# A change to a kernel

A Trainium2 kernel in Tile for eight cores. Each change is traced through the code before it is run; then its result is given, and at the end why.

## The inputs

From the reference program:

~~~python
D_MODEL = 1024
BATCH = 1
SEQ = 1024
DEPTH = 1
N_MIXERS = 3
N_POOL_LAYERS = len(range(0, DEPTH, N_MIXERS))
N_SC_LAYERS = len(range(1, DEPTH, N_MIXERS))
N_CF_LAYERS = len(range(2, DEPTH, N_MIXERS))
POOL_WINDOWS = (2, 4, 8, 16)
N_POOL_GROUPS = len(POOL_WINDOWS)
POOL_GROUP_DIM = D_MODEL // N_POOL_GROUPS
MAX_POOL = max(POOL_WINDOWS)
SHORT_CONV_WIDTH = 3
CONFORMER_KERNEL = 31
N_EXPERTS = 32
TOP_K = 4
EXPERT_DIM = D_MODEL
SWIGLU_LIMIT = 7.0
SWIGLU_ALPHA = 1.702
EXPERT_BLOCK = 128
DEEPNORM_ALPHA = (2.0 * DEPTH) ** 0.25
DEEPNORM_BETA = (8.0 * DEPTH) ** -0.25
LN_EPS = 1e-5
kernel_name = "hybrid_pool_shortconv_conformer_moe_deepnorm"
_drawn_inputs = setup_float32
def setup_float32(seed: int = 0) -> dict:
    key = jax.random.key(0)
    keys = iter(jax.random.split(key, 32))
    def nrm(shape, scale):
        return scale * jax.random.normal(next(keys), shape, jnp.float32)
    d, f = D_MODEL, EXPERT_DIM
    return {
        "x": nrm((BATCH, SEQ, d), 1.0),
        "pool_w": nrm((N_POOL_LAYERS, N_POOL_GROUPS, POOL_GROUP_DIM, POOL_GROUP_DIM),
                      DEEPNORM_BETA * POOL_GROUP_DIM ** -0.5),
        "pool_scale": 1.0 + nrm((N_POOL_LAYERS, d), 0.1),
        "sc_w_in": nrm((N_SC_LAYERS, d, 3 * d), d ** -0.5),
        "sc_conv_w": nrm((N_SC_LAYERS, SHORT_CONV_WIDTH, d), SHORT_CONV_WIDTH ** -0.5),
        "sc_w_out": nrm((N_SC_LAYERS, d, d), DEEPNORM_BETA * d ** -0.5),
        "cf_w_in": nrm((N_CF_LAYERS, d, 2 * d), d ** -0.5),
        "cf_b_in": nrm((N_CF_LAYERS, 2 * d), 0.02),
        "cf_dw_w": nrm((N_CF_LAYERS, CONFORMER_KERNEL, d), CONFORMER_KERNEL ** -0.5),
        "cf_dw_b": nrm((N_CF_LAYERS, d), 0.02),
        "cf_ln_g": 1.0 + nrm((N_CF_LAYERS, d), 0.02),
        "cf_ln_b": nrm((N_CF_LAYERS, d), 0.02),
        "cf_w_out": nrm((N_CF_LAYERS, d, d), DEEPNORM_BETA * d ** -0.5),
        "cf_b_out": nrm((N_CF_LAYERS, d), 0.02),
        "mix_ln_g": 1.0 + nrm((DEPTH, d), 0.02),
        "mix_ln_b": nrm((DEPTH, d), 0.02),
        "router_w": nrm((DEPTH, d, N_EXPERTS), d ** -0.5),
        "router_b": nrm((DEPTH, N_EXPERTS), 0.01),
        "moe_w_gu": nrm((DEPTH, N_EXPERTS, d, 2 * f), d ** -0.5),
        "moe_b_gu": nrm((DEPTH, N_EXPERTS, 2 * f), 0.02),
        "moe_w_dn": nrm((DEPTH, N_EXPERTS, f, d), DEEPNORM_BETA * f ** -0.5),
        "moe_b_dn": nrm((DEPTH, N_EXPERTS, d), 0.02),
        "ffn_ln_g": 1.0 + nrm((DEPTH, d), 0.02),
        "ffn_ln_b": nrm((DEPTH, d), 0.02),
    }
def setup_float32(seed=0):
    import zlib
    import numpy as np
    out = dict(_drawn_inputs(seed))
    spreads = {}
    factors = {'router_b': 3.529,
     'moe_b_gu': 8.0,
     'moe_b_dn': 6.427,
     'ffn_ln_g': 2.813,
     'ffn_ln_b': 2.909}
    for name, (base, spread) in spreads.items():
        noise = np.random.default_rng([zlib.crc32(name.encode()), seed]).standard_normal(out[name].shape)
        drawn = base * np.exp(spread * noise) if base else spread * noise
        out[name] = jnp.asarray(drawn.astype(out[name].dtype))
    for name, factor in factors.items():
        out[name] = (out[name] * factor).astype(out[name].dtype)
    return out
def setup_inputs():
    return {k: jnp.asarray(v).astype(jnp.bfloat16) for k, v in setup_float32(0).items()}
~~~

## The kernel

This version passes the check below.

~~~python
import numpy as np
import ml_dtypes
import concourse.bass as bass
from concourse import mybir
BF = mybir.dt.bfloat16
F32 = mybir.dt.float32
I32 = mybir.dt.int32
U32 = mybir.dt.uint32
A = mybir.AluOpType
ACT = mybir.ActivationFunctionType
AX = mybir.AxisListType
ALPHA = 2.0 ** 0.25
EPS = 1e-5 / (ALPHA * ALPHA)
W = 192
GROUPS = [list(range(8))]
def input_shard_spec():
    ax = ("core_a", "core_b", "hbm")
    return {
        "moe_w_gu": (None, ax, None, None),
        "moe_b_gu": (None, ax, None),
        "moe_w_dn": (None, ax, None, None),
    }
def _band_table():
    t = np.zeros((8, 128, 2, 4, 128), np.float32)
    s = np.arange(128)[:, None]
    q = np.arange(128)[None, :]
    for r in range(8):
        for g, w in enumerate((2, 4, 8, 16)):
            cnt = np.minimum(r * 128 + q + 1, w).astype(np.float32)
            own = ((q - s >= 0) & (q - s < w)) / cnt - (q == s)
            t[r, :, 0, g] = own
            if r:
                d = q + 128 - s
                t[r, :, 1, g] = ((d >= 0) & (d < w)) / cnt
    return t.reshape(8, 128, 1024).astype(ml_dtypes.bfloat16)
def _consts():
    i = np.arange(128)
    c = np.zeros((128, 320), np.float32)
    c[:, :128] = np.eye(128)
    c[:, 128:256] = i[:, None] < i[None, :]
    c[:, 256:288] = np.arange(32)[None]
    c[:, 288:320] = np.arange(1, 33)[None]
    return c.astype(ml_dtypes.bfloat16)
def kernel(tc, ins, outs):
    nc = tc.nc
    out = outs[0]
    V, S, P, T, Y = nc.vector, nc.scalar, nc.gpsimd, nc.tensor, nc.sync
    x = ins["x"][0]
    band = nc.inline_tensor(_band_table(), name="band")
    cst = nc.inline_tensor(_consts(), name="cst")
    pid = Y.partition_id()
    with (
        tc.sbuf_pool(name="per", bufs=1) as per,
        tc.sbuf_pool(name="wts", bufs=5) as wts,
        tc.sbuf_pool(name="act", bufs=2) as act,
        tc.psum_pool(name="ps", bufs=2) as ps,
    ):
        early_cm = tc.sbuf_pool(name="early", bufs=1)
        early = early_cm.__enter__()
        def bank(tag, shape, dt=F32):
            return ps.tile(shape, dt, name=tag + "_t", tag=tag)
        xall = per.tile([128, 8, 1024], BF, name="xall")
        posl = per.tile([128, 8, 4], BF, name="posl")
        recv = [per.tile([128, 8, 32, 8], BF, name=f"recv{e}") for e in range(4)]
        xo = early.tile([128, 1024], BF, name="xo")
        halo = early.tile([128, 1024], BF, name="halo")
        bt = early.tile([128, 2, 4, 128], BF, name="bt")
        con = per.tile([128, 320], BF, name="con")
        wp = early.tile([128, 4, 2, 256], BF, name="wp")
        scb = early.tile([128, 1024], BF, name="scb")
        V.memset(halo[:], 0)
        Y.dma_start(out=xo[:], in_=x[bass.ds(pid * 128, 128), :])
        Y.dma_start(out=bt[:], in_=band[bass.ds(pid, 1)].rearrange("o p (a g t) -> (o p) a g t", a=2, g=4))
        hoff = ((pid + 7) % 8) * 128 + 112
        Y.dma_start(out=halo[112:128, :], in_=x[bass.ds(hoff, 16), :])
        S.dma_start(out=con[:], in_=cst[:, :])
        S.dma_start(out=wp[:], in_=ins["pool_w"][0].rearrange("g (k p) e -> p g k e", p=128))
        S.dma_start(out=scb[:], in_=ins["pool_scale"][0].partition_broadcast(128))
        ident = con[:, 0:128]
        tri = con[:, 128:256]
        iota0 = con[:, 256:288]
        iota1 = con[:, 288:320]
        wr = early.tile([128, 8, 32], BF, name="wr")
        gcol = early.tile([128, 8], BF, name="gcol")
        bcol = early.tile([128, 8], BF, name="bcol")
        rbb = per.tile([128, 32], BF, name="rbb")
        mg = early.tile([128, 1024], BF, name="mg")
        mb = early.tile([128, 1024], BF, name="mb")
        fg = per.tile([128, 1024], BF, name="fg")
        fb = per.tile([128, 1024], BF, name="fb")
        bdn = per.tile([32, 1024], BF, name="bdn")
        bgu = per.tile([32, 256], BF, name="bgu")
        def bc(name):
            return ins[name][0].partition_broadcast(128)
        P.dma_start(out=wr[:], in_=ins["router_w"][0].rearrange("(k p) e -> p k e", p=128))
        P.dma_start(out=gcol[:], in_=ins["mix_ln_g"][0].rearrange("(k p) -> p k", p=128), allow_slow_non_contiguous=True)
        P.dma_start(out=bcol[:], in_=ins["mix_ln_b"][0].rearrange("(k p) -> p k", p=128), allow_slow_non_contiguous=True)
        P.dma_start(out=rbb[:], in_=bc("router_b"))
        P.dma_start(out=mg[:], in_=bc("mix_ln_g"))
        P.dma_start(out=mb[:], in_=bc("mix_ln_b"))
        P.dma_start(out=bgu[:], in_=ins["moe_b_gu"][0].rearrange("e (f c) -> (e f) c", c=256))
        P.dma_start(out=bdn[:], in_=ins["moe_b_dn"][0])
        P.dma_start(out=fg[:], in_=bc("ffn_ln_g"))
        P.dma_start(out=fb[:], in_=bc("ffn_ln_b"))
        wgu, wdn = [], []
        for e in range(4):
            row = []
            for h in range(2):
                w = wts.tile([128, 8, 1024], BF, name="wch", tag="w")
                Y.dma_start(
                    out=w[:],
                    in_=ins["moe_w_gu"][0, e].rearrange("(k p) f -> p k f", p=128)[:, :, h * 1024:(h + 1) * 1024],
                )
                row.append(w)
            wgu.append(row)
            w = wts.tile([128, 8, 1024], BF, name="wch", tag="w")
            Y.dma_start(out=w[:], in_=ins["moe_w_dn"][0, e].rearrange("(k p) f -> p k f", p=128))
            wdn.append(w)
        epst = per.tile([128, 1], F32, name="epst")
        V.memset(epst[:], EPS)
        dum = per.tile([128, 1], F32, name="dum")
        def preload(f):
            S.activation(dum[:], epst[:], f)
        preload(ACT.Sqrt)
        onesf = early.tile([128, 128], F32, name="onesf")
        V.memset(onesf[:], 1.0)
        ones1 = per.tile([128, 1], BF, name="ones1")
        V.memset(ones1[:], 1.0)
        zer = per.tile([128, 32], BF, name="zer")
        V.memset(zer[:], 0.0)
        gw = early.tile([128, 8, 32], F32, name="gw")
        bw = early.tile([128, 8, 32], F32, name="bw")
        wc = early.tile([128, 8, 32], F32, name="wc")
        biasr = per.tile([128, 32], F32, name="biasr")
        V.tensor_tensor(gw[:], wr[:], gcol[:].unsqueeze(2).to_broadcast([128, 8, 32]), A.mult)
        V.tensor_tensor(bw[:], wr[:], bcol[:].unsqueeze(2).to_broadcast([128, 8, 32]), A.mult)
        gps = bank("gu", [128, 2, 32])
        for k in range(8):
            T.matmul(gps[:, 0, :], lhsT=onesf[:], rhs=gw[:, k, :], start=k == 0, stop=k == 7)
        for k in range(8):
            T.matmul(gps[:, 1, :], lhsT=onesf[:], rhs=bw[:, k, :], start=k == 0, stop=k == 7)
        V.scalar_tensor_tensor(wc[:], gps[:, 0, :].unsqueeze(1).to_broadcast([128, 8, 32]), -1.0 / 1024, gw[:], A.mult, A.add)
        V.tensor_tensor(biasr[:], gps[:, 1, :], rbb[:], A.add)
        bps = bank("gu", [128, 2, 32], BF)
        for u in range(2):
            T.transpose(bps[:, u, :], bgu[:].rearrange("a (c u) -> a u c", u=2)[:, u, :], ident[:32, :32])
        bg = per.tile([128, 32], F32, name="bg")
        bu1 = per.tile([128, 32], F32, name="bu1")
        V.tensor_copy(bg[:], bps[:, 0, :])
        V.tensor_scalar(bu1[:], bps[:, 1, :], 1.0, 1.0 / 1.702, A.add, A.mult)
        dT = early.tile([128, 8, 128], BF, name="dT")
        for h in range(2):
            dps = bank("y", [128, 4, 128])
            for j in range(4):
                i = 4 * h + j
                T.matmul(dps[:, j, :], lhsT=xo[:, i * 128:(i + 1) * 128], rhs=bt[:, 0, i // 2, :], start=True, stop=False)
                T.matmul(dps[:, j, :], lhsT=halo[:, i * 128:(i + 1) * 128], rhs=bt[:, 1, i // 2, :], start=False, stop=True)
            if h == 0:
                S.copy(dT[:, 0:4, :], dps[:])
            else:
                V.tensor_copy(dT[:, 4:8, :], dps[:])
        wps = early.tile([128, 4, 2, 256], BF, name="wps")
        for k in range(2):
            V.scalar_tensor_tensor(
                wps[:, :, k, :], wp[:, :, k, :], 1.0 / ALPHA, scb[:].rearrange("p (g e) -> p g e", g=4), A.mult, A.mult)
        zps = []
        for h in range(2):
            z = bank("acc", [128, 512])
            T.matmul(z[:], lhsT=ident, rhs=xo[:, h * 512:(h + 1) * 512], start=True, stop=False, skip_group_check=True)
            for gg in range(2):
                g = 2 * h + gg
                for k in range(2):
                    T.matmul(z[:, gg * 256:(gg + 1) * 256], lhsT=dT[:, 2 * g + k, :], rhs=wps[:, g, k, :],
                             start=False, stop=gg == 1 and k == 1, skip_group_check=True)
            zps.append(z)
        zT = early.tile([128, 8, 128], F32, name="zT")
        for h in range(2):
            zt = bank("disp", [128, 4, 128])
            for j in range(4):
                i = 4 * h + j
                g, eo = i // 2, (i % 2) * 128
                T.matmul(zt[:, j, :], lhsT=xo[:, i * 128:(i + 1) * 128], rhs=ident, start=True, stop=False)
                for k in range(2):
                    T.matmul(zt[:, j, :], lhsT=wps[:, g, k, eo:eo + 128], rhs=dT[:, 2 * g + k, :], start=False, stop=k == 1)
            S.copy(zT[:, 4 * h:4 * h + 4, :], zt[:])
        lps = bank("gu", [128, 32])
        for i in range(8):
            T.matmul(lps[:], lhsT=zT[:, i, :], rhs=wc[:, i, :], start=i == 0, stop=i == 7)
        def ln_stats(banks, pre):
            st = per.tile([128, 2, 6], F32, name=pre + "st")
            mv = per.tile([128, 2], F32, name=pre + "mv")
            rstd = per.tile([128, 1], F32, name=pre + "rstd")
            nmr = per.tile([128, 1], F32, name=pre + "nmr")
            for h in range(2):
                V.bn_stats(st[:, h, :], banks[h][:])
            V.bn_aggr(mv[:], st[:])
            S.activation(rstd[:], mv[:, 1:2], ACT.Sqrt, bias=epst[:, 0:1])
            V.reciprocal(rstd[:], rstd[:])
            V.scalar_tensor_tensor(nmr[:], mv[:, 0:1], -1.0, rstd[:], A.mult, A.mult)
            return rstd, nmr
        rstd, nmr = ln_stats(zps, "a")
        lg = per.tile([128, 32], F32, name="lg")
        V.scalar_tensor_tensor(lg[:], lps[:], rstd[:, 0:1], biasr[:], A.mult, A.add)
        m8 = per.tile([128, 8], F32, name="m8")
        i8 = per.tile([128, 8], U32, name="i8")
        idf = per.tile([128, 4], F32, name="idf")
        eq = per.tile([128, 4, 32], BF, name="eq")
        mask = per.tile([128, 32], BF, name="mask")
        V.max(m8[:], lg[:])
        V.max_index(i8[:], m8[:], lg[:])
        V.tensor_copy(idf[:], i8[:, 0:4])
        V.tensor_tensor(eq[:], iota0.unsqueeze(1).to_broadcast([128, 4, 32]), idf[:].unsqueeze(2).to_broadcast([128, 4, 32]), A.is_equal)
        with nc.allow_low_precision("0/1 sums"):
            V.tensor_reduce(mask[:], eq[:].rearrange("p k e -> p e k"), AX.X, A.add)
        pps = bank("gu", [128, 32])
        T.matmul(pps[:], lhsT=tri, rhs=mask[:], start=True, stop=True)
        pos1 = per.tile([128, 32], BF, name="pos1")
        V.scalar_tensor_tensor(pos1[:], pps[:], 1.0, mask[:], A.add, A.mult)
        xh = early.tile([128, 1024], BF, name="xh")
        xm = per.tile([128, 1024], BF, name="xm")
        for h in range(2):
            sl = slice(h * 512, (h + 1) * 512)
            S.activation(xh[:, sl], zps[h][:], ACT.Identity, bias=nmr[:, 0:1], scale=rstd[:, 0:1])
            V.tensor_tensor(xh[:, sl], xh[:, sl], mg[:, sl], A.mult)
            V.tensor_tensor(xm[:, sl], xh[:, sl], mb[:, sl], A.add)
        def cores(out_t, in_ap, **kw):
            with tc.collective(replica_groups=GROUPS, shared_outs=[out_t[:]], sems=1) as cc:
                n = cc.remote_dma_broadcast_einops(out_t[:], in_ap, remote_sem=cc.sems[0], **kw)
                cc.wait_inc(cc.sems[0], n, acquire=[out_t[:]])
        cores(posl, pos1[:], rearrange="R p (S e) -> S p R e")
        cores(xall, xm[:], repeat="R p f -> S p R f")
        nm = per.tile([128, 1], F32, name="nm")
        ex = per.tile([128, 4], F32, name="ex")
        sm = per.tile([128, 1], F32, name="sm")
        gq = early.tile([128, 4, 32], F32, name="gq")
        gate = per.tile([128, 32], F32, name="gate")
        gateb = per.tile([128, 32], BF, name="gateb")
        V.tensor_scalar(nm[:], m8[:, 0:1], -1.0, None, A.mult)
        S.activation(ex[:], m8[:, 0:4], ACT.Exp, bias=nm[:, 0:1], accum_out=sm[:])
        V.reciprocal(sm[:], sm[:])
        V.tensor_scalar(ex[:], ex[:], sm[:, 0:1], 1.0 / ALPHA, A.mult, A.mult)
        V.tensor_tensor(gq[:], eq[:], ex[:].unsqueeze(2).to_broadcast([128, 4, 32]), A.mult)
        V.tensor_reduce(gate[:], gq[:].rearrange("p k e -> p e k"), AX.X, A.add)
        V.tensor_copy(gateb[:], gate[:])
        preload(ACT.Silu)
        early_cm.__exit__(None, None, None)
        late_cm = tc.sbuf_pool(name="late", bufs=1, reuse_waits="tile")
        late = late_cm.__enter__()
        zall = late.tile([128, 8, 1024], BF, name="zall")
        mk = per.tile([128, 8, 4], BF, name="mk")
        V.tensor_scalar(mk[:], posl[:], 0.0, None, A.is_gt)
        ops = bank("gu", [1, 8, 4])
        T.matmul(ops[:], lhsT=ones1[:], rhs=zer[:].rearrange("p (a b) -> p a b", a=8), start=True, stop=False, skip_group_check=True)
        for c in range(7):
            T.matmul(ops[:, c + 1:8, :], lhsT=ones1[:], rhs=mk[:, c:c + 1, :].to_broadcast([128, 7 - c, 4]),
                     start=False, stop=c == 6, skip_group_check=True)
        offi = per.tile([1, 4, 8], I32, name="offi")
        V.tensor_scalar(offi[:], ops[:].rearrange("o c e -> o e c"), float(W - 32), None, A.min)
        both = (mybir.EngineType.DVE, mybir.EngineType.Activation)
        sdisp = per.tile([128, 4, 8, 32], BF, name="sdisp")
        for e in range(4):
            V.tensor_tensor(sdisp[:, e], posl[:, :, e:e + 1].to_broadcast([128, 8, 32]),
                            iota1.unsqueeze(1).to_broadcast([128, 8, 32]), A.is_equal)
        selT = per.tile([128, 4, 2, 128], BF, name="selT")
        def make_sel(e):
            r = act.tile([128, 8, 32], BF, name="rsel")
            ge = gateb[:].rearrange("p (s e) -> p s e", e=4)[:, :, e:e + 1].to_broadcast([128, 8, 32])
            pe = pos1[:].rearrange("p (s e) -> p s e", e=4)[:, :, e:e + 1].to_broadcast([128, 8, 32])
            V.tensor_tensor(r[:], pe, iota1.unsqueeze(1).to_broadcast([128, 8, 32]), A.is_equal)
            V.tensor_tensor(r[:], r[:], ge, A.mult)
            tp = bank("disp", [128, 2, 128], BF)
            for h in range(2):
                T.transpose(tp[:, h, :], r[:, 4 * h:4 * h + 4, :].rearrange("p s j -> p (s j)"), ident)
            V.tensor_copy(selT[:, e], tp[:])
        acc = []
        def open_acc():
            gt = bank("disp", [32, 128], BF)
            T.transpose(gt[:], gateb[:], ident)
            gts = per.tile([32, 128], BF, name="gts")
            V.tensor_copy(gts[:], gt[:])
            for h in range(2):
                a = bank("acc", [128, 512])
                T.matmul(a[:], lhsT=ident, rhs=xm[:, h * 512:(h + 1) * 512], start=True, stop=False)
                T.matmul(a[:], lhsT=gts[:], rhs=bdn[:, h * 512:(h + 1) * 512], start=False, stop=False)
                acc.append(a)
        def combine(e):
            for h in range(2):
                tp = bank("disp", [128, 8, 128], BF)
                for d in range(8):
                    T.transpose(tp[:, d, :], recv[e][:, 4 * h:4 * h + 4, :, d].rearrange("p s j -> p (s j)"), ident)
                ys = act.tile([128, 8, 128], BF, name="ys")
                S.copy(ys[:, 0:4, :], tp[:, 0:4, :])
                V.tensor_copy(ys[:, 4:8, :], tp[:, 4:8, :])
                for q in range(2):
                    T.matmul(acc[q][:], lhsT=selT[:, e, h, :], rhs=ys[:, 4 * q:4 * q + 4, :].rearrange("p a b -> p (a b)"),
                             start=False, stop=e == 3 and h == 1)
        for e in range(4):
            _, offs = nc.values_load_multi_w_load_instructions(
                offi[0:1, e, :], engines=both, min_val=0, max_val=W - 32,
                skip_runtime_bounds_check_because="clamped to W - 32 when written; sums of counts are >= 0")
            xa = [act.tile([128, 4, W], BF, name=f"xa{q}") for q in range(2)]
            P.memset(xa[0][:], 0)
            P.memset(xa[1][:], 0)
            for c2 in range(4):
                dp = bank("disp", [128, 2, 8, 32])
                for cc in range(2):
                    for d in range(8):
                        T.matmul(dp[:, cc, d, :], lhsT=xall[:, 2 * c2 + cc, d * 128:(d + 1) * 128],
                                 rhs=sdisp[:, e, 2 * c2 + cc, :], start=True, stop=True)
                for cc in range(2):
                    o = offs[2 * c2 + cc]
                    V.tensor_copy(xa[0][:, :, bass.ds(o, 32)], dp[:, cc, 0:4, :])
                    S.copy(xa[1][:, :, bass.ds(o, 32)], dp[:, cc, 4:8, :])
            gm = act.tile([128, 8, W], BF, name="gm")
            um = act.tile([128, 8, W], BF, name="um")
            sg = act.tile([128, 8, W], BF, name="sg")
            for f in range(8):
                gp = bank("gu", [128, 2, 256])
                wv = wgu[e][f // 4][:].rearrange("p k (f u) -> p k u f", u=2)
                fo = (f % 4) * 128
                for u in range(2):
                    for k in range(8):
                        T.matmul(gp[:, u, 0:W], lhsT=wv[:, k, u, fo:fo + 128], rhs=xa[k // 4][:, k % 4, :],
                                 start=k == 0, stop=k == 7)
                col = e * 8 + f
                V.tensor_scalar(gm[:, f, :], gp[:, 0, 0:W], bg[:, col:col + 1], 7.0, A.add, A.min)
                S.activation(um[:, f, :], gp[:, 1, 0:W], ACT.Identity, bias=bu1[:, col:col + 1], scale=1.0 / 1.702)
                if f % 4 == 3:
                    q = slice(f - 3, f + 1)
                    S.activation(sg[:, q], gm[:, q], ACT.Silu, scale=1.702)
                    V.tensor_scalar(um[:, q], um[:, q], -6.0 / 1.702, 8.0 / 1.702, A.max, A.min)
                    V.tensor_tensor(gm[:, q], sg[:, q], um[:, q], A.mult)
            if e == 3:
                preload(ACT.Sqrt)
            yS = act.tile([128, 8, 32, 8], BF, name="yS")
            for d2 in range(4):
                yp = bank("y", [128, 2, 256])
                for dd in range(2):
                    d = 2 * d2 + dd
                    for f in range(8):
                        T.matmul(yp[:, dd, 0:W], lhsT=wdn[e][:, f, d * 128:(d + 1) * 128], rhs=gm[:, f, :],
                                 start=f == 0, stop=f == 7)
                for c in range(8):
                    src = yp[:, :, bass.ds(offs[c], 32)]
                    if c % 2 == 0:
                        V.tensor_copy(yS[:, c, :, 2 * d2:2 * d2 + 2].rearrange("p j d -> p d j"), src)
                    else:
                        S.copy(yS[:, c, :, 2 * d2:2 * d2 + 2].rearrange("p j d -> p d j"), src)
            cores(recv[e], yS[:], rearrange="R p S j d -> S p R j d")
            make_sel(e)
            if e == 0:
                open_acc()
        for e in range(4):
            combine(e)
        rs2, nm2 = ln_stats(acc, "b")
        zo = per.tile([128, 1024], BF, name="zo")
        for h in range(2):
            sl = slice(h * 512, (h + 1) * 512)
            S.activation(zo[:, sl], acc[h][:], ACT.Identity, bias=nm2[:, 0:1], scale=rs2[:, 0:1])
            V.tensor_tensor(zo[:, sl], zo[:, sl], fg[:, sl], A.mult)
            V.tensor_tensor(zo[:, sl], zo[:, sl], fb[:, sl], A.add)
        cores(zall, zo[:], repeat="R p f -> S p R f")
        Y.dma_start(out=out[0].rearrange("(r p) f -> p r f", p=128), in_=zall[:])
        late_cm.__exit__(None, None, None)
~~~

## The check

Each version is built for the chip and then run in the instruction-level simulator with its race detector on. The run must end, and the outputs must be finite and agree with the reference within bounds. A version can fail by a data race, a semaphore race, a deadlock, NaN or inf, wrong values, a read of memory that it has not written, or a refusal by the build. The simulator fills memory that was never written with NaN and refuses most reads of bytes that still belong to an earlier tile. Tile gives a tile its slot at its first write; tiles of one tag take their slots in the order in which the code first writes them, while other ready work may be reordered; a deadlock over slots is found when the kernel is built.

## Change 1, to the kernel above

~~~diff
--- before.py
+++ after.py
@@ -11,7 +11,7 @@
 AX = mybir.AxisListType
 ALPHA = 2.0 ** 0.25
 EPS = 1e-5 / (ALPHA * ALPHA)
-W = 192
+W = 256
 GROUPS = [list(range(8))]
 def input_shard_spec():
     ax = ("core_a", "core_b", "hbm")
@@ -48,10 +48,11 @@
     x = ins["x"][0]
     band = nc.inline_tensor(_band_table(), name="band")
     cst = nc.inline_tensor(_consts(), name="cst")
+    selt = nc.inline_tensor(np.repeat(np.eye(6), 128, axis=1).astype(ml_dtypes.bfloat16), name="selt")
     pid = Y.partition_id()
     with (
         tc.sbuf_pool(name="per", bufs=1) as per,
-        tc.sbuf_pool(name="wts", bufs=5) as wts,
+        tc.sbuf_pool(name="wts", bufs=17) as wts,
         tc.sbuf_pool(name="act", bufs=2) as act,
         tc.psum_pool(name="ps", bufs=2) as ps,
     ):
@@ -62,85 +63,102 @@
         xall = per.tile([128, 8, 1024], BF, name="xall")
         posl = per.tile([128, 8, 4], BF, name="posl")
         recv = [per.tile([128, 8, 32, 8], BF, name=f"recv{e}") for e in range(4)]
+        hid = [[per.tile([128, 8, W], BF, name=f"hid{i}{j}") for j in range(3)] for i in range(2)]
+        for i in range(2):
+            for j in range(1, 3):
+                P.memset(hid[i][j][:], 0)
+        for i in range(2):
+            yz = bank("y", [128, 2, W])
+            V.memset(yz[:], 0)
         xo = early.tile([128, 1024], BF, name="xo")
         halo = early.tile([128, 1024], BF, name="halo")
         bt = early.tile([128, 2, 4, 128], BF, name="bt")
         con = per.tile([128, 320], BF, name="con")
         wp = early.tile([128, 4, 2, 256], BF, name="wp")
-        scb = early.tile([128, 1024], BF, name="scb")
+        wr = early.tile([128, 8, 32], BF, name="wr")
+        rows = per.tile([6, 1024], BF, name="rows")
+        selr = per.tile([6, 6, 128], BF, name="selr")
+        bdn = per.tile([32, 1024], BF, name="bdn")
+        bgu = per.tile([32, 256], BF, name="bgu")
         V.memset(halo[:], 0)
         Y.dma_start(out=xo[:], in_=x[bass.ds(pid * 128, 128), :])
         Y.dma_start(out=bt[:], in_=band[bass.ds(pid, 1)].rearrange("o p (a g t) -> (o p) a g t", a=2, g=4))
         hoff = ((pid + 7) % 8) * 128 + 112
         Y.dma_start(out=halo[112:128, :], in_=x[bass.ds(hoff, 16), :])
+        def row(i, name, n=1024):
+            S.dma_start(out=rows[i:i + 1, 0:n], in_=ins[name][0:1, :])
+        V.memset(rows[:], 0)
         S.dma_start(out=con[:], in_=cst[:, :])
+        S.dma_start(out=selr[:], in_=selt[:, :].rearrange("p (i t) -> p i t", i=6))
+        row(0, "pool_scale")
         S.dma_start(out=wp[:], in_=ins["pool_w"][0].rearrange("g (k p) e -> p g k e", p=128))
-        S.dma_start(out=scb[:], in_=ins["pool_scale"][0].partition_broadcast(128))
+        S.dma_start(out=wr[:], in_=ins["router_w"][0].rearrange("(k p) e -> p k e", p=128))
+        row(1, "mix_ln_g")
+        row(2, "mix_ln_b")
+        row(3, "router_b", 32)
+        S.dma_start(out=bgu[:], in_=ins["moe_b_gu"][0].rearrange("e (f c) -> (e f) c", c=256))
+        S.dma_start(out=bdn[:], in_=ins["moe_b_dn"][0])
+        row(4, "ffn_ln_g")
+        row(5, "ffn_ln_b")
         ident = con[:, 0:128]
         tri = con[:, 128:256]
         iota0 = con[:, 256:288]
         iota1 = con[:, 288:320]
-        wr = early.tile([128, 8, 32], BF, name="wr")
-        gcol = early.tile([128, 8], BF, name="gcol")
-        bcol = early.tile([128, 8], BF, name="bcol")
-        rbb = per.tile([128, 32], BF, name="rbb")
         mg = early.tile([128, 1024], BF, name="mg")
         mb = early.tile([128, 1024], BF, name="mb")
         fg = per.tile([128, 1024], BF, name="fg")
         fb = per.tile([128, 1024], BF, name="fb")
-        bdn = per.tile([32, 1024], BF, name="bdn")
-        bgu = per.tile([32, 256], BF, name="bgu")
-        def bc(name):
-            return ins[name][0].partition_broadcast(128)
-        P.dma_start(out=wr[:], in_=ins["router_w"][0].rearrange("(k p) e -> p k e", p=128))
-        P.dma_start(out=gcol[:], in_=ins["mix_ln_g"][0].rearrange("(k p) -> p k", p=128), allow_slow_non_contiguous=True)
-        P.dma_start(out=bcol[:], in_=ins["mix_ln_b"][0].rearrange("(k p) -> p k", p=128), allow_slow_non_contiguous=True)
-        P.dma_start(out=rbb[:], in_=bc("router_b"))
-        P.dma_start(out=mg[:], in_=bc("mix_ln_g"))
-        P.dma_start(out=mb[:], in_=bc("mix_ln_b"))
-        P.dma_start(out=bgu[:], in_=ins["moe_b_gu"][0].rearrange("e (f c) -> (e f) c", c=256))
-        P.dma_start(out=bdn[:], in_=ins["moe_b_dn"][0])
-        P.dma_start(out=fg[:], in_=bc("ffn_ln_g"))
-        P.dma_start(out=fb[:], in_=bc("ffn_ln_b"))
         wgu, wdn = [], []
         for e in range(4):
-            row = []
-            for h in range(2):
-                w = wts.tile([128, 8, 1024], BF, name="wch", tag="w")
-                Y.dma_start(
-                    out=w[:],
-                    in_=ins["moe_w_gu"][0, e].rearrange("(k p) f -> p k f", p=128)[:, :, h * 1024:(h + 1) * 1024],
-                )
-                row.append(w)
-            wgu.append(row)
-            w = wts.tile([128, 8, 1024], BF, name="wch", tag="w")
-            Y.dma_start(out=w[:], in_=ins["moe_w_dn"][0, e].rearrange("(k p) f -> p k f", p=128))
-            wdn.append(w)
+            for row_, name in ((wgu, "moe_w_gu"), (wdn, "moe_w_dn")):
+                src = ins[name][0, e].rearrange("(k p) f -> p k f", p=128)
+                pcs = []
+                for q in range(src.shape[2] // 256):
+                    w = wts.tile([128, 8, 256], BF, name="wch", tag="w")
+                    Y.dma_start(out=w[:], in_=src[:, :, q * 256:(q + 1) * 256])
+                    pcs.append(w)
+                row_.append(pcs)
         epst = per.tile([128, 1], F32, name="epst")
         V.memset(epst[:], EPS)
         dum = per.tile([128, 1], F32, name="dum")
-        def preload(f):
-            S.activation(dum[:], epst[:], f)
-        preload(ACT.Sqrt)
+        def preload(f, after):
+            S.activation(dum[:], after, f)
+        preload(ACT.Sqrt, epst[:])
         onesf = early.tile([128, 128], F32, name="onesf")
         V.memset(onesf[:], 1.0)
         ones1 = per.tile([128, 1], BF, name="ones1")
         V.memset(ones1[:], 1.0)
-        zer = per.tile([128, 32], BF, name="zer")
+        zer = per.tile([128, 36], BF, name="zer")
         V.memset(zer[:], 0.0)
+        def bcast(i, dst, tag="disp"):
+            for h in range(2):
+                bp = bank(tag, [128, 512])
+                T.matmul(bp[:], lhsT=selr[:, i, :], rhs=rows[:, h * 512:(h + 1) * 512], start=True, stop=True)
+                S.copy(dst[:, h * 512:(h + 1) * 512], bp[:])
+        wps = early.tile([128, 4, 2, 256], BF, name="wps")
+        for h in range(2):
+            bp = bank("disp", [128, 2, 256])
+            T.matmul(bp[:], lhsT=selr[:, 0, :], rhs=rows[:, h * 512:(h + 1) * 512], start=True, stop=True)
+            for k in range(2):
+                V.scalar_tensor_tensor(wps[:, 2 * h:2 * h + 2, k, :], wp[:, 2 * h:2 * h + 2, k, :], 1.0 / ALPHA, bp[:], A.mult, A.mult)
+        cps = bank("gu", [128, 2, 8])
+        for j in range(2):
+            for k in range(8):
+                T.matmul(cps[:, j, k:k + 1], lhsT=rows[:, k * 128:(k + 1) * 128], rhs=selr[:, 1 + j, 0:1], start=True, stop=True)
         gw = early.tile([128, 8, 32], F32, name="gw")
         bw = early.tile([128, 8, 32], F32, name="bw")
         wc = early.tile([128, 8, 32], F32, name="wc")
         biasr = per.tile([128, 32], F32, name="biasr")
-        V.tensor_tensor(gw[:], wr[:], gcol[:].unsqueeze(2).to_broadcast([128, 8, 32]), A.mult)
-        V.tensor_tensor(bw[:], wr[:], bcol[:].unsqueeze(2).to_broadcast([128, 8, 32]), A.mult)
+        V.tensor_tensor(gw[:], wr[:], cps[:, 0, :].unsqueeze(2).to_broadcast([128, 8, 32]), A.mult)
+        V.tensor_tensor(bw[:], wr[:], cps[:, 1, :].unsqueeze(2).to_broadcast([128, 8, 32]), A.mult)
         gps = bank("gu", [128, 2, 32])
         for k in range(8):
             T.matmul(gps[:, 0, :], lhsT=onesf[:], rhs=gw[:, k, :], start=k == 0, stop=k == 7)
         for k in range(8):
-            T.matmul(gps[:, 1, :], lhsT=onesf[:], rhs=bw[:, k, :], start=k == 0, stop=k == 7)
+            T.matmul(gps[:, 1, :], lhsT=onesf[:], rhs=bw[:, k, :], start=k == 0, stop=False)
+        T.matmul(gps[:, 1, :], lhsT=selr[:, 3, :], rhs=rows[:, 0:32], start=False, stop=True)
         V.scalar_tensor_tensor(wc[:], gps[:, 0, :].unsqueeze(1).to_broadcast([128, 8, 32]), -1.0 / 1024, gw[:], A.mult, A.add)
-        V.tensor_tensor(biasr[:], gps[:, 1, :], rbb[:], A.add)
+        V.tensor_copy(biasr[:], gps[:, 1, :])
         bps = bank("gu", [128, 2, 32], BF)
         for u in range(2):
             T.transpose(bps[:, u, :], bgu[:].rearrange("a (c u) -> a u c", u=2)[:, u, :], ident[:32, :32])
@@ -159,10 +177,6 @@
                 S.copy(dT[:, 0:4, :], dps[:])
             else:
                 V.tensor_copy(dT[:, 4:8, :], dps[:])
-        wps = early.tile([128, 4, 2, 256], BF, name="wps")
-        for k in range(2):
-            V.scalar_tensor_tensor(
-                wps[:, :, k, :], wp[:, :, k, :], 1.0 / ALPHA, scb[:].rearrange("p (g e) -> p g e", g=4), A.mult, A.mult)
         zps = []
         for h in range(2):
             z = bank("acc", [128, 512])
@@ -198,6 +212,8 @@
             V.reciprocal(rstd[:], rstd[:])
             V.scalar_tensor_tensor(nmr[:], mv[:, 0:1], -1.0, rstd[:], A.mult, A.mult)
             return rstd, nmr
+        bcast(1, mg)
+        bcast(2, mb)
         rstd, nmr = ln_stats(zps, "a")
         lg = per.tile([128, 32], F32, name="lg")
         V.scalar_tensor_tensor(lg[:], lps[:], rstd[:, 0:1], biasr[:], A.mult, A.add)
@@ -227,8 +243,11 @@
             with tc.collective(replica_groups=GROUPS, shared_outs=[out_t[:]], sems=1) as cc:
                 n = cc.remote_dma_broadcast_einops(out_t[:], in_ap, remote_sem=cc.sems[0], **kw)
                 cc.wait_inc(cc.sems[0], n, acquire=[out_t[:]])
-        cores(posl, pos1[:], rearrange="R p (S e) -> S p R e")
-        cores(xall, xm[:], repeat="R p f -> S p R f")
+        with tc.collective(replica_groups=GROUPS, shared_outs=[posl[:], xall[:]], sems=2) as cc:
+            n = cc.remote_dma_broadcast_einops(posl[:], pos1[:], remote_sem=cc.sems[0], rearrange="R p (S e) -> S p R e")
+            n2 = cc.remote_dma_broadcast_einops(xall[:], xm[:], remote_sem=cc.sems[1], repeat="R p f -> S p R f")
+            cc.wait_inc(cc.sems[0], n, acquire=[posl[:]])
+            cc.wait_inc(cc.sems[1], n2, acquire=[xall[:]])
         nm = per.tile([128, 1], F32, name="nm")
         ex = per.tile([128, 4], F32, name="ex")
         sm = per.tile([128, 1], F32, name="sm")
@@ -242,21 +261,24 @@
         V.tensor_tensor(gq[:], eq[:], ex[:].unsqueeze(2).to_broadcast([128, 4, 32]), A.mult)
         V.tensor_reduce(gate[:], gq[:].rearrange("p k e -> p e k"), AX.X, A.add)
         V.tensor_copy(gateb[:], gate[:])
-        preload(ACT.Silu)
+        preload(ACT.Silu, sm[:])
         early_cm.__exit__(None, None, None)
         late_cm = tc.sbuf_pool(name="late", bufs=1, reuse_waits="tile")
         late = late_cm.__enter__()
         zall = late.tile([128, 8, 1024], BF, name="zall")
         mk = per.tile([128, 8, 4], BF, name="mk")
         V.tensor_scalar(mk[:], posl[:], 0.0, None, A.is_gt)
-        ops = bank("gu", [1, 8, 4])
-        T.matmul(ops[:], lhsT=ones1[:], rhs=zer[:].rearrange("p (a b) -> p a b", a=8), start=True, stop=False, skip_group_check=True)
-        for c in range(7):
-            T.matmul(ops[:, c + 1:8, :], lhsT=ones1[:], rhs=mk[:, c:c + 1, :].to_broadcast([128, 7 - c, 4]),
-                     start=False, stop=c == 6, skip_group_check=True)
-        offi = per.tile([1, 4, 8], I32, name="offi")
-        V.tensor_scalar(offi[:], ops[:].rearrange("o c e -> o e c"), float(W - 32), None, A.min)
+        V.scalar_tensor_tensor(mk[:], posl[:], 32.0, mk[:], A.is_le, A.mult)
+        ops = bank("gu", [1, 9, 4])
+        T.matmul(ops[:], lhsT=ones1[:], rhs=zer[:].rearrange("p (a b) -> p a b", b=4), start=True, stop=False, skip_group_check=True)
+        for c in range(8):
+            T.matmul(ops[:, c + 1:9, :], lhsT=ones1[:], rhs=mk[:, c:c + 1, :].to_broadcast([128, 8 - c, 4]),
+                     start=False, stop=c == 7, skip_group_check=True)
+        offi = per.tile([1, 4, 9], I32, name="offi")
+        V.tensor_copy(offi[:], ops[:].rearrange("o c e -> o e c"))
+        V.tensor_scalar(offi[:, :, 8:9], offi[:, :, 8:9], 1.0, None, A.max)
         both = (mybir.EngineType.DVE, mybir.EngineType.Activation)
+        trio = both + (mybir.EngineType.PE,)
         sdisp = per.tile([128, 4, 8, 32], BF, name="sdisp")
         for e in range(4):
             V.tensor_tensor(sdisp[:, e], posl[:, :, e:e + 1].to_broadcast([128, 8, 32]),
@@ -294,13 +316,25 @@
                 for q in range(2):
                     T.matmul(acc[q][:], lhsT=selT[:, e, h, :], rhs=ys[:, 4 * q:4 * q + 4, :].rearrange("p a b -> p (a b)"),
                              start=False, stop=e == 3 and h == 1)
-        for e in range(4):
+        def load_offsets(e):
             _, offs = nc.values_load_multi_w_load_instructions(
-                offi[0:1, e, :], engines=both, min_val=0, max_val=W - 32,
-                skip_runtime_bounds_check_because="clamped to W - 32 when written; sums of counts are >= 0")
+                offi[0:1, e, 0:8], engines=both, min_val=0, max_val=W - 32,
+                skip_runtime_bounds_check_because="a sum of at most 7 cell counts, each at most 32")
+            _, (n,) = nc.values_load_multi_w_load_instructions(
+                offi[0:1, e, 8:9], engines=trio, min_val=1, max_val=W,
+                skip_runtime_bounds_check_because="a sum of 8 cell counts, each at most 32, and at least 1")
+            one = [(1, n), (1, 1), (1, 1), (1, 1)]
+            four = [(1, n), (W, 4), (1, 1), (1, 1)]
+            i = 2 * (e % 2)
+            regs = {}
+            T.move_shape([T.shape_register(i)], [one])
+            for eng in (V, S):
+                eng.move_shape([eng.shape_register(i), eng.shape_register(i + 1)], [one, four])
+            for eng in (T, V, S):
+                regs[eng] = (eng.shape_register(i), eng.shape_register(i + 1))
+            return offs, regs
+        def dispatch(e, offs):
             xa = [act.tile([128, 4, W], BF, name=f"xa{q}") for q in range(2)]
-            P.memset(xa[0][:], 0)
-            P.memset(xa[1][:], 0)
             for c2 in range(4):
                 dp = bank("disp", [128, 2, 8, 32])
                 for cc in range(2):
@@ -311,47 +345,57 @@
                     o = offs[2 * c2 + cc]
                     V.tensor_copy(xa[0][:, :, bass.ds(o, 32)], dp[:, cc, 0:4, :])
                     S.copy(xa[1][:, :, bass.ds(o, 32)], dp[:, cc, 4:8, :])
-            gm = act.tile([128, 8, W], BF, name="gm")
-            um = act.tile([128, 8, W], BF, name="um")
-            sg = act.tile([128, 8, W], BF, name="sg")
+            return xa
+        for e in range(4):
+            make_sel(e)
+        open_acc()
+        offs, regs = load_offsets(0)
+        xa = dispatch(0, offs)
+        for e in range(4):
+            p1, v1, v4, s1, s4 = regs[T][0], *regs[V], *regs[S]
+            gm, um, sg = hid[e % 2]
             for f in range(8):
-                gp = bank("gu", [128, 2, 256])
-                wv = wgu[e][f // 4][:].rearrange("p k (f u) -> p k u f", u=2)
-                fo = (f % 4) * 128
+                gp = bank("gu", [128, 2, W])
+                wv = wgu[e][f][:].rearrange("p k (f u) -> p k u f", u=2)
                 for u in range(2):
                     for k in range(8):
-                        T.matmul(gp[:, u, 0:W], lhsT=wv[:, k, u, fo:fo + 128], rhs=xa[k // 4][:, k % 4, :],
-                                 start=k == 0, stop=k == 7)
+                        T.matmul(gp[:, u, :].shape_from_register(p1), lhsT=wv[:, k, u, :],
+                                 rhs=xa[k // 4][:, k % 4, :].shape_from_register(p1), start=k == 0, stop=k == 7)
                 col = e * 8 + f
-                V.tensor_scalar(gm[:, f, :], gp[:, 0, 0:W], bg[:, col:col + 1], 7.0, A.add, A.min)
-                S.activation(um[:, f, :], gp[:, 1, 0:W], ACT.Identity, bias=bu1[:, col:col + 1], scale=1.0 / 1.702)
+                V.tensor_scalar(gm[:, f, :].shape_from_register(v1), gp[:, 0, :].shape_from_register(v1), bg[:, col:col + 1], 7.0, A.add, A.min)
+                S.activation(um[:, f, :].shape_from_register(s1), gp[:, 1, :].shape_from_register(s1), ACT.Identity,
+                             bias=bu1[:, col:col + 1], scale=1.0 / 1.702)
                 if f % 4 == 3:
                     q = slice(f - 3, f + 1)
-                    S.activation(sg[:, q], gm[:, q], ACT.Silu, scale=1.702)
-                    V.tensor_scalar(um[:, q], um[:, q], -6.0 / 1.702, 8.0 / 1.702, A.max, A.min)
+                    S.activation(sg[:, q].shape_from_register(s4), gm[:, q].shape_from_register(s4), ACT.Silu, scale=1.702)
+                    V.tensor_scalar(um[:, q].shape_from_register(v4), um[:, q].shape_from_register(v4), -6.0 / 1.702, 8.0 / 1.702, A.max, A.min)
                     V.tensor_tensor(gm[:, q], sg[:, q], um[:, q], A.mult)
-            if e == 3:
-                preload(ACT.Sqrt)
+            cur = offs
+            if e < 3:
+                offs, regs = load_offsets(e + 1)
+                xa = dispatch(e + 1, offs)
+            else:
+                preload(ACT.Sqrt, sg[:, 7, 0:1])
+            if e:
+                combine(e - 1)
             yS = act.tile([128, 8, 32, 8], BF, name="yS")
             for d2 in range(4):
-                yp = bank("y", [128, 2, 256])
+                yp = bank("y", [128, 2, W])
                 for dd in range(2):
                     d = 2 * d2 + dd
                     for f in range(8):
-                        T.matmul(yp[:, dd, 0:W], lhsT=wdn[e][:, f, d * 128:(d + 1) * 128], rhs=gm[:, f, :],
-                                 start=f == 0, stop=f == 7)
+                        T.matmul(yp[:, dd, :].shape_from_register(p1), lhsT=wdn[e][d2][:, f, dd * 128:(dd + 1) * 128],
+                                 rhs=gm[:, f, :].shape_from_register(p1), start=f == 0, stop=f == 7)
                 for c in range(8):
-                    src = yp[:, :, bass.ds(offs[c], 32)]
+                    src = yp[:, :, bass.ds(cur[c], 32)]
                     if c % 2 == 0:
                         V.tensor_copy(yS[:, c, :, 2 * d2:2 * d2 + 2].rearrange("p j d -> p d j"), src)
                     else:
                         S.copy(yS[:, c, :, 2 * d2:2 * d2 + 2].rearrange("p j d -> p d j"), src)
             cores(recv[e], yS[:], rearrange="R p S j d -> S p R j d")
-            make_sel(e)
-            if e == 0:
-                open_acc()
-        for e in range(4):
-            combine(e)
+        combine(3)
+        bcast(4, fg, "gu")
+        bcast(5, fb, "gu")
         rs2, nm2 = ln_stats(acc, "b")
         zo = per.tile([128, 1024], BF, name="zo")
         for h in range(2):
~~~

### Trace

1. The hunks, in the diff's order.
- `W` goes from 192 to 256. This touches the `xa` tiles and the hidden tiles.
- `selt` is a new constant of shape [6, 768]. `wts` goes from 5 to 17 buffers.
- Six persistent `hid` tiles are added, four of them memset by GpSimd, along with two `yz` tiles on PSUM tag "y", memset by VectorE.
- Broadcast DMAs become rows in `rows` on the scalar queue, spread by matmul with `selr`. `scb`, `gcol`, `bcol` and `rbb` disappear.
- Weights load in 256-column pieces, 12 per expert.
- `wps`, `gw`, `bw`, `biasr`, `mg` and `mb` now come from PSUM tiles on tags "disp" and "gu". `preload` takes its input.
- The `posl` and `xall` broadcasts share one collective with two semaphores.
- `mk` drops positions above 32; `ops` and `offi` gain a ninth entry, the total n.
- `load_offsets` fills shape registers. `dispatch` loses the `xa` memsets.
- The gate/up and down matmuls and most elementwise work run over n columns. `combine` moves into the loop, and `fg`, `fb` are filled at the end.

2. SBUF space per partition. `wts`: 17 * 4096 = 69632. `act`: 2 * (512 + 2048 + 2048 + 2048 + 4096) = 21504. `per`: `xall` 16384, `recv` 16384, `hid` 24576, and about 21000 for the rest. `early` is about 31200, above `late`'s 16384. The sum is near 201000 bytes, under the roughly 208 KiB (212992 bytes) the Trainium skill leaves usable on its SBUF page. The margin exceeds 5 KiB. PSUM: four tags of two buffers at one bank each, and `[128, 2, W]` fp32 is exactly 2 KiB, so eight banks hold.

3. Constants and rows. `np.repeat(np.eye(6), 128, axis=1)` gives entry (p, 128i + t) = 1 where p == i, so `selr[:, i, :]` as `lhsT` copies row i to 128 partitions. `V.memset(rows[:], 0)` precedes every `row(...)`, and Tile orders the overlap; row 3 fills 32 columns and `rows[:, 0:32]` reads those. `cps[:, j, k:k+1]` takes `rows[:, k*128:(k+1)*128]` transposed, selecting row 1 + j, which equals the old `gcol` and `bcol` layout. Each VectorE operation has one PSUM input (`cps` with `wr`, `bp` with `wp`). The router bias enters as the last matmul of the `gps[:, 1]` group. Values agree.

4. Weight slots. Tile 17 of the sequence is `wgu[1][5]`; it takes slot 0 after the f = 0 matmuls of expert 0. Middle: expert 0's down pieces sit in slots 8 to 11. The load order equals the consumption order: eight gate/up, then four down. The last, piece 47, waits for piece 30. `wgu[e][f]` covers 128 interleaved pairs, as `fo` did, and `wdn[e][d2][:, f, dd*128:...]` is column block 2*d2 + dd. No cycle appears.

5. Offsets. A cell has at most 32 counted rows after `A.is_le`, so off[7] is at most 224 = W - 32 and n at most 256. `ops[:, c+1:9, :]` has 8 - c rows, matching the broadcast, with c = 7 writing only row 8. `zer` grew to 36 = 9 * 4. n is raised to at least 1. These fit the stated bounds.

6. Are unwritten `xa` columns read without the memsets? Writes cover off[c] to off[c] + 32 and off[c+1] is at most off[c] + 32, so the union is 0 to off[7] + 32, which is at least n. The read is `xa[k // 4][:, k % 4, :].shape_from_register(p1)`, n columns. That closes it.

7. Hidden tiles. `V.tensor_tensor(gm[:, q], sg[:, q], um[:, q], A.mult)` reads all 256 columns. For e = 0 and 1, columns past n hold the memset zeros; for e = 2 and 3 they hold finite values of the same tiles. `hid` is persistent, so its bytes never change owner. `gm` past n is read only after this write, if at all. Closed by `P.memset(hid[i][j][:], 0)`.

8. Shape registers. `one` is (1, n); `four` is (1, n), (W, 4), which matches `[128, 4, W]`. Parity e % 2 keeps e's pair alive while e + 1 is loaded; the pair is rewritten in iteration e + 1, after e's down matmuls in program order. Whether the builder orders register rewrites under rescheduling is not printed.

9. Collectives. Each broadcast has its own semaphore with its own `wait_inc`, so increments do not mix. In-loop `combine(e - 1)` reads `recv[e-1]` after its acquire; each `recv` is written once. `make_sel` uses `gateb` and `pos1`, ready beforehand. The "acc" banks open after `zps` is drained, before `combine(0)`.

10. The "y" banks. First writers: `yz` twice (the memsets), then `dps` twice, each filling all 512 columns, then the `yp` tiles. A `yp` writes `yp[:, dd, :].shape_from_register(p1)`: columns 0 to n - 1 of each half. It is then read with `src = yp[:, :, bass.ds(cur[c], 32)]`, a fixed width of 32. For c = 7 the read ends at off[7] + 32, while n = off[7] + count[7].
With 128 tokens choosing 4 of 32 experts, a cell averages 16 rows. Example: counts of 16 give off[7] = 112, n = 128; the read covers 112 to 143, and 128 to 143 were not written by this `yp`. In the passing code the matmul wrote `yp[:, dd, 0:W]` with offsets capped at W - 32, so every read column was written.

11. Does `yz` cover this? Its memset puts zeros in the two slots, but `dps` overwrites both banks and the slots pass to `yp`. For e = 0, d2 = 0 the columns past n hold `dps` values; for d2 = 2 they still do, because the slot's previous `yp` wrote the same n columns. Numerically this is harmless: the values are finite, and the surplus j rows meet zero rows of `selT`. Neither NaN nor wrong output follows.
By ownership, though, those bytes were last written by an earlier tile, and the check refuses most reads of bytes that still belong to one. The memset belongs to `yz`, not to `yp`. The remaining doubt is whether a register-shaped write is credited over its full static extent `yp[:, dd, :]`, which the printed lines do not say.

12. Tail. `preload(ACT.Sqrt, sg[:, 7, 0:1])` reads a column written since n is at least 1. `bcast(4, fg, "gu")` and `bcast(5, fb, "gu")` precede the final multiplies, on banks free after the last `gp`. Both close.

13. Weighing. Arithmetic, offsets, slots, collectives and space hold. The one fault that stands is the 32-wide read of `yp` past n, met first in expert 0's down projection at c = 7 on nearly any data and on every schedule. The forecast is a refused read of another tile's bytes; a pass remains possible if register-shaped writes claim the whole slice, since the stale values are finite and unused.

Verdict before the run: it reads memory that it has not written, or goes out of bounds (chance of passing: 46 in 100).

### Result

The version read memory that it had not written, or went out of bounds.

~~~text
concourse.bass_interp.WorkerFailure: Worker process crashed during simulation: 1 (exit code 1), 2 (exit code 1), 3 (exit code 1), 4 (exit code 1), 5 (exit code 1), 6 (exit code 1), 7 (exit code 1), 8 (exit code 1)
Worker 1 raised RuntimeError: Attempt to read data for psum tensor y_t_941 (id: 44) accessed memory that's potentially conflicting with
- y_t_338 (line 62, id: 9)
(The other workers' errors are in this exception's `raised`, and on stderr.)
~~~

## Trying a fix

Steps 10 and 11 found it: y_t_941 is a `yp`, y_t_338 an earlier tile of tag "y". If ids count `bank` calls from one, 44 is the first `yp`, 9 the second `dps`. The two zeroed tiles must themselves receive every down projection; `dps` moves to "disp".

~~~diff
--- before.py
+++ after.py
@@ -68,7 +68,7 @@
             for j in range(1, 3):
                 P.memset(hid[i][j][:], 0)
+        yz = [bank("y", [128, 2, W]) for i in range(2)]
         for i in range(2):
-            yz = bank("y", [128, 2, W])
-            V.memset(yz[:], 0)
+            V.memset(yz[i][:], 0)
         xo = early.tile([128, 1024], BF, name="xo")
         halo = early.tile([128, 1024], BF, name="halo")
@@ -169,5 +169,5 @@
         dT = early.tile([128, 8, 128], BF, name="dT")
         for h in range(2):
-            dps = bank("y", [128, 4, 128])
+            dps = bank("disp", [128, 4, 128])
             for j in range(4):
                 i = 4 * h + j
@@ -381,5 +381,5 @@
             yS = act.tile([128, 8, 32, 8], BF, name="yS")
             for d2 in range(4):
-                yp = bank("y", [128, 2, W])
+                yp = yz[d2 % 2]
                 for dd in range(2):
                     d = 2 * d2 + dd
~~~

Every column read past n now belongs to the same tile, holding its zeros or finite values of an earlier expert, and `selT` has zero rows for them. Tag "y" keeps two banks and is never rotated. On "disp", `dps` falls between `bp` and `zt`, whose readers do not wait on later tiles, so no slot cycle arises. The main risk is a hidden second fault, in the register-shaped accesses or the offsets, which ran only up to the first `yp`. Chance of passing: 82 in 100.

The patched version stopped with an error in the simulator.

~~~text
concourse.bass_interp.WorkerFailure: Worker process crashed during simulation: 1 (exit code 1), 2 (exit code 1), 3 (exit code 1), 4 (exit code 1), 5 (exit code 1), 6 (exit code 1), 7 (exit code 1), 8 (exit code 1)
Worker 1 raised AssertionError: Valid range for Sqrt on the Scalar Engine is [0.0, 3.32306998946229e35], got -0.20410156
(The other workers' errors are in this exception's `raised`, and on stderr.)
~~~

### A second try, on top of the first

The first fault is gone: the run passes the `yp` reads and reaches the end of expert 3, where a slip that it hid shows. Step 12 checked only that the column is written, not its sign. `preload(ACT.Sqrt, sg[:, 7, 0:1])`, added by the change, takes a square root of Silu outputs, which are negative for every negative input and no lower than about -0.28. The message's -0.20410156 lies there and equals 209/1024, a bf16 value, like `sg`; the Sqrt in `ln_stats` takes a variance plus `EPS`. As it is called here, with no scale or bias, the preload needs an input of at least 0 that still depends on the last Silu. VectorE can clamp the column into `dum` with `A.max`, and `dum` then feeds the preload. `epst` would lose that ordering. The other preloads take `epst` and `sm`, a reciprocal of summed exponentials, both positive.

~~~diff
--- before.py
+++ after.py
@@ -376,5 +376,6 @@
                 xa = dispatch(e + 1, offs)
             else:
-                preload(ACT.Sqrt, sg[:, 7, 0:1])
+                V.tensor_scalar(dum[:], sg[:, 7, 0:1], 0.0, None, A.max)
+                preload(ACT.Sqrt, dum[:])
             if e:
                 combine(e - 1)
~~~

The Sqrt now receives 0 or a positive number, inside the printed range. `dum` has one fp32 column per partition, so the preload reads and writes the same column; Tile orders the clamp before it and after the earlier preloads. No result reads `dum`, and no space is added. What remains untried includes the last combine, the `fg` and `fb` rows and the final collective, where a further hidden fault could still show. Chance of passing: 87 in 100.

The patched version passed the check.

The pass confirms the square-root repair and shows no third fault; it was not run on a chip. The patches cure both faults: the down projection reads a zeroed tile of its own, and the Sqrt input is clamped. They give up "disp" banks to `dps`, a move no run tested alone, and add one VectorE instruction before the preload. Try 1's match of ids to `bank` calls is a guess about numbering. Try 2's "reaches the end of expert 3" goes too far: `preload(ACT.Sqrt, sg[:, 7, 0:1])` stands before expert 3's down projection, so that projection was untried as well.

## Why change 1 failed

Two rules decide the case. The check states the first: most reads of bytes that still belong to an earlier tile are refused. The memset wrote `yz`, and `dps` wrote the banks after it; neither is a write of `yp`. The passing kernel met it by writing `yp[:, dd, 0:W]` with offsets capped at W - 32. By the code, the stale values were finite and met zero rows of `selT`, so a chip would not be harmed by them (not run).

The second comes from the simulator's message: a Sqrt input may not be negative. The passing kernel's `preload(ACT.Sqrt)` always read `epst`, which holds the positive `EPS`. No result reads `dum`, so this slip reached no output value.

The trace in hindsight. Step 10 decided the first fault, with step 11 separating ownership from value. The first result settles step 11's open doubt: a register-shaped write is not credited over the whole slice. Step 12 asked whether the preload's input is written and left its sign unasked, so step 13's "The one fault that stands" missed the square root of a Silu output. Step 8 rested on unprinted builder behaviour, and said so. Step 13's c = 7 as the first place is not confirmed by the message: if cells 6 and 7 together hold fewer than 32 rows, c = 6 passes n as well.

To carry over. When a change makes a matmul write a register-chosen number of columns into a pooled PSUM tile, compare that count with every fixed-width read of the tile; a memset of an earlier tile on the same tag does not cover the gap. When a dummy activation gets a new input for the sake of order, check that input's range too.
